# A change to a kernel

A Trainium2 kernel in Tile. Each change is traced through the code before it is run; then its result is given, and at the end why.

## The inputs

From the reference program:

~~~python
D_MODEL = 1024
BATCH = 1
SEQ = 1024
DEPTH = 1
CHUNK = 64
N_MEM = 256
NORM_EPS = 1e-6
RW_HEAD = 64
RW_HEADS = D_MODEL // RW_HEAD
RW_WIDTH = RW_HEADS * RW_HEAD
RW_DECAY_RANK = 64
RW_ICLR_RANK = 64
RW_GATE_RANK = 160
RW_LN_EPS = 64e-5
RW_COLS = 3 * RW_WIDTH + RW_DECAY_RANK + RW_ICLR_RANK + RW_GATE_RANK
RW_SPLITS = (RW_WIDTH, 2 * RW_WIDTH, 3 * RW_WIDTH,
             3 * RW_WIDTH + RW_DECAY_RANK,
             3 * RW_WIDTH + RW_DECAY_RANK + RW_ICLR_RANK)
HG_KEY = 128
HG_HEADS = D_MODEL // HG_KEY
HG_VAL = D_MODEL // HG_HEADS
HG_WIDTH = HG_HEADS * HG_KEY
HG_VWIDTH = HG_HEADS * HG_VAL
HG_COLS = 2 * HG_WIDTH + 2 * HG_VWIDTH
HG_SPLITS = (HG_WIDTH, 2 * HG_WIDTH, 2 * HG_WIDTH + HG_VWIDTH)
GATE_COLS = 2 * D_MODEL
IN_COLS = RW_COLS + HG_COLS + GATE_COLS
XA_HEADS = 4
XA_HEAD = D_MODEL // XA_HEADS
D_FF = ((8 * D_MODEL + 3 * 256 - 1) // (3 * 256)) * 256
kernel_name = 'rwkv7_hgrn2_griffin_merge_block'
_drawn_inputs = setup_inputs
def setup_inputs(seed: int = 0) -> dict:
    key = jax.random.key(seed)
    ks = iter(jax.random.split(key, 32))
    L, D = DEPTH, D_MODEL
    def nrm(shape, scale):
        return scale * jax.random.normal(next(ks), shape, jnp.float32)
    def gain(shape):
        return 1.0 + nrm(shape, 0.02)
    return {
        'x': nrm((BATCH, SEQ, D), 1.0),
        'mem': nrm((BATCH, N_MEM, D), 1.0),
        'norm_mix_g': gain((L, D)),
        'w_in': nrm((L, D, IN_COLS), D ** -0.5),
        'rw_mu': jax.random.uniform(next(ks), (L, RW_COLS), jnp.float32),
        'rw_w0': -1.0 + nrm((L, RW_WIDTH), 0.5),
        'rw_w2': nrm((L, RW_DECAY_RANK, RW_WIDTH), 0.5 * RW_DECAY_RANK ** -0.5),
        'rw_a0': nrm((L, RW_WIDTH), 0.1),
        'rw_a2': nrm((L, RW_ICLR_RANK, RW_WIDTH), 0.5 * RW_ICLR_RANK ** -0.5),
        'rw_g2': nrm((L, RW_GATE_RANK, RW_WIDTH), RW_GATE_RANK ** -0.5),
        'rw_k_k': 0.85 + nrm((L, RW_WIDTH), 0.02),
        'rw_k_a': gain((L, RW_WIDTH)),
        'rw_r_k': nrm((L, RW_HEADS, RW_HEAD), 0.1),
        'rw_ln_w': gain((L, RW_WIDTH)),
        'rw_ln_b': nrm((L, RW_WIDTH), 0.02),
        'hg_lb_logits': nrm((L + 1, HG_WIDTH), 0.5),
        'hg_norm_g': gain((L, HG_VAL)),
        'w_out': nrm((L, D, D), D ** -0.5),
        'norm_xa_g': gain((L, D)),
        'norm_mem_g': gain((L, D)),
        'xa_wq': nrm((L, D, D), D ** -0.5),
        'xa_wk': nrm((L, D, D), D ** -0.5),
        'xa_wv': nrm((L, D, D), D ** -0.5),
        'xa_wo': nrm((L, D, D), D ** -0.5),
        'norm_ffn_g': gain((L, D)),
        'ffn_w1': nrm((L, D, D_FF), D ** -0.5),
        'ffn_w3': nrm((L, D, D_FF), D ** -0.5),
        'ffn_w2': nrm((L, D_FF, D), D_FF ** -0.5),
        'norm_final_g': gain((D,)),
    }
def setup_inputs(seed=0):
    import zlib
    import numpy as np
    out = dict(_drawn_inputs(seed))
    spreads = {}
    factors = {'norm_mix_g': 3.561,
     'rw_w2': 2.93,
     'rw_a0': 3.72,
     'rw_k_k': 64.0,
     'rw_k_a': 8.0,
     'rw_ln_w': 64.0,
     'rw_ln_b': 64.0,
     'hg_lb_logits': 2.853,
     'hg_norm_g': 21.666,
     'norm_xa_g': 8.0,
     'norm_mem_g': 8.0,
     'norm_ffn_g': 22.387,
     'norm_final_g': 7.475}
    for name, (base, spread) in spreads.items():
        noise = np.random.default_rng([zlib.crc32(name.encode()), seed]).standard_normal(out[name].shape)
        drawn = base * np.exp(spread * noise) if base else spread * noise
        out[name] = __import__('jax').numpy.asarray(drawn.astype(out[name].dtype))
    for name, factor in factors.items():
        out[name] = (out[name] * factor).astype(out[name].dtype)
    return out
~~~

## The kernel

This version passes the check below. Parts that the changes do not touch are left out, as marked.

~~~python
import math
from contextlib import ExitStack
import concourse.bass as bass
import concourse.tile as tile
from concourse import mybir
from concourse.masks import make_identity
from concourse._compat import with_exitstack
F32 = mybir.dt.float32
F32R = mybir.dt.float32r
AF = mybir.ActivationFunctionType
ALU = mybir.AluOpType
AX = mybir.AxisListType
PSUM = bass.MemoryType.PSUM
DRAM = bass.MemoryType.DRAM
P = 128
D = 1024
S = 1024
KT = D // P
HALF = 512
NHALF = S // HALF
EPS = 1e-6
RW_LN_EPS = 64e-5
# ... lines 23 to 25 left out
HGC = 4096
@with_exitstack
def tile_trunk(ctx, tc, x, mem, norm_mix_g, w_in, rw_mu, rw_w0, rw_w2, rw_a0, rw_a2, rw_g2,
# ... lines 29 to 34 left out
    const = ctx.enter_context(tc.tile_pool(name="const", bufs=1))
# ... lines 36 to 41 left out
    nhalf = const.tile([P, 8], F32, name="nhalf")
# ... lines 43 to 54 left out
        at = 0
# ... lines 56 to 100 left out
    def rstd(dst, ss, tmp, n, inv, eps):
        nc.vector.tensor_scalar(tmp, ss, inv, eps, op0=ALU.mult, op1=ALU.add)
        nc.gpsimd.tensor_tensor(dst, tmp, nhalf[:, 0:n], op=ALU.pow)
    def split(hi, lo, src, hi_eng="act", lo_eng="pool"):
        if hi_eng == "act":
            nc.scalar.activation(hi, src, AF.Copy)
        else:
            nc.vector.tensor_copy(hi, src)
        e = nc.gpsimd if lo_eng == "pool" else nc.vector
        e.tensor_tensor(lo, src, hi.bitcast(F32), op=ALU.subtract)
    def load_split(pool, src, k0, n, hi, lo, step, bufs, alt=False, **eng):
# ... lines 112 to 114 left out
            raw = pool.tile([P, step, n], F32, tag="wraw", name="wraw", bufs=bufs)
# ... lines 116 to 123 left out
    def normalize(src, pool, junk=None):
# ... lines 125 to 127 left out
            junk = pool.tile([P, D], mybir.dt.bfloat16, tag="junk", name="junk", bufs=1)
# ... lines 129 to 133 left out
    def transpose_split(src, g, hi, lo, tsl, psp, tag="tr", k0=0, kn=KT):
# ... lines 135 to 158 left out
    vd_ = scratch("v_d", [S, D])
# ... lines 160 to 173 left out
    wpool = mix.enter_context(tpool(name="w_in", bufs=2))
    def load_w(col, n=P):
        hi = wpool.tile([P, KT, P], F32R, tag="whi", name="whi")
        lo = wpool.tile([P, KT, P], F32R, tag="wlo", name="wlo")
# ... lines 178 to 180 left out
    C = 128
    rst = const.tile([P, HALF], mybir.dt.bfloat16, name="rst128")
# ... lines 183 to 195 left out
        same = {}
# ... lines 197 to 213 left out
        nc.vector.tensor_tensor(diff, same[4], same[32], op=ALU.subtract)
# ... lines 215 to 226 left out
    def rw_prep(rctx):
        cp = rctx.enter_context(tpool(name="rp_c", bufs=1))
        fp = rctx.enter_context(tpool(name="rp_f", bufs=2))
# ... lines 230 to 283 left out
        def factors(j, h, tiles):
# ... lines 285 to 287 left out
            T = lambda name: fp.tile([P, HALF], F32, tag="tmp", name=name, bufs=9)
# ... lines 289 to 311 left out
            BK = fp.tile([P, 8, 2, 64], F32, tag="BK", name="BK")
# ... lines 313 to 352 left out
        with tpool(name="a0", bufs=2) as a0:
            flat = lambda t: t.rearrange("p c t -> p (c t)")
            bk = [flat(fp.tile([P, 8, P], F32, tag="BK", name="tok")) for _ in range(2)]
# ... lines 356 to 360 left out
            junk = vz[1][:, 0:HALF].bitcast(mybir.dt.bfloat16)
# ... lines 362 to 383 left out
            ms = [flat(fp.tile([P, 8, P], F32, tag="BK", name="tok")) for _ in range(NMT)]
# ... lines 385 to 406 left out
        for t, n in ((0, 128), (1, 32)):
# ... lines 408 to 411 left out
                w = tuple(wpool.tile([P, KT, P], F32R, tag=tg, name=tg) for tg in ("whi", "wlo"))
# ... lines 413 to 417 left out
            for h in range(NHALF):
# ... lines 419 to 422 left out
                if t == 0:
                    split(sh[:, hs], sl_[:, hs], xg)
                else:
                    nc.scalar.activation(sh[0:m, hs], xg[0:m, :], AF.Copy)
                    nc.vector.tensor_tensor(sh[32:64, hs], xg[32:64, :], sh[32:64, hs].bitcast(F32), op=ALU.subtract)
            sg.append((sh, sl_))
        next(pending.pop(0), None)
        for c in range(2):
            cs = slice(c * HALF, (c + 1) * HALF)
            raw = fp.tile([P, HALF], F32, tag="k", name="g2r", bufs=4)
            nc.sync.dma_start(out=raw, in_=rw_g2[0, 0:128, cs])
            gh = fp.tile([P, HALF], F32R, tag="g2h", name="g2h", bufs=1)
            gl = fp.tile([P, HALF], F32R, tag="g2l", name="g2l", bufs=1)
            split(gh, gl, raw)
            raw = fp.tile([P, HALF], F32, tag="k", name="g2r", bufs=4)
            for a in range(3):
                nc.sync.dma_start(out=raw[32 * a:32 * a + 32, :], in_=rw_g2[0, 128:160, cs])
            g3 = fp.tile([P, HALF], F32R, tag="g2s", name="g2s", bufs=1)
            nc.scalar.activation(g3[0:96, :], raw[0:96, :], AF.Copy)
            nc.vector.tensor_tensor(g3[64:96, :], raw[64:96, :], g3[64:96, :].bitcast(F32), op=ALU.subtract)
            for jj in range(4):
                fs = slice(jj * P, (jj + 1) * P)
                for h in range(NHALF):
# ... lines 446 to 450 left out
                    nc.scalar.activation(gt, ps, AF.Copy)
# ... lines 452 to 454 left out
    def mixing(mctx):
        cp = mctx.enter_context(tpool(name="mx_c", bufs=1))
        fp = mctx.enter_context(tpool(name="rc_f", bufs=1))
        jp = mctx.enter_context(tpool(name="rc_j", bufs=2))
# ... lines 459 to 464 left out
        H = [slice(64 * hh, 64 * hh + 64) for hh in range(2)]
        sc = gp.tile([P, 4, C], F32, name="sc")
        nc.gpsimd.memset(sc, 0.0)
        ARs = [cp.tile([P, 8, 4, 64], F32, name=f"AR{i}") for i in range(2)]
        for t in ARs:
            for hh in range(2):
                nc.gpsimd.memset(t[H[1 - hh], :, 1 + hh, :], 0.0)
        U = cp.tile([P, 8, 64], F32, name="U")
# ... lines 473 to 486 stand in the diff
            if r is None:
# ... lines 488 to 498 stand in the diff
                    return False
                locks.add(lock)
                return True
            return f
        NJ = 2 * (S // P)
# ... lines 504 to 527 stand in the diff
                    nc.sync.dma_start(out=AR[H[hh], c::2, 2 * hh:2 * hh + 2, :].rearrange("p j a t -> p j (a t)"),
                                      in_=ard[j0:j0 + 4, h, H[hh], c0 + c, :].rearrange("j p t -> p j t"))
            BK = fp.tile([P, 8, P], F32, tag="BK", name="BK")
            nc.sync.dma_start(out=BK.rearrange("p (j c) t -> p j (c t)", c=2),
# ... lines 532 to 538 stand in the diff
                pscs = [pw.tile([P, 4, 2, 64], F32, tag="w", name=f"psc{hh}") for hh in range(2)]
                for e in range(c4.start, c4.stop):
                    for hh in range(2):
                        nc.tensor.matmul(pscs[hh][:, e - c4.start, :, :].rearrange("p a t -> p (a t)"), BK[H[hh], e, :],
                                         AR[H[hh], e, 2 * hh:2 * hh + 2, :].rearrange("p a t -> p (a t)"),
                                         start=True, stop=True)
                for hh in range(2):
                    hs, ks_, psc = H[hh], H[1 - hh], pscs[hh]
# ... lines 547 to 572 stand in the diff
            Af = Aq.rearrange("p s t -> p (s t)")
            nc.vector.tensor_tensor(x, A2[:, :, 1, :], Af[:, 1:1024:66].unsqueeze(2).to_broadcast([P, 16, 32]),
                                    op=ALU.mult)
# ... lines 576 to 582 stand in the diff
                    pr = fp.tile([P, 8, 2, 32], F32, tag="pr", name="pr")
                    nc.vector.tensor_tensor(
# ... lines 585 to 597 stand in the diff
                    y1, y2 = slice(64 * hh, 64 * hh + 32), slice(64 * hh + 32, 64 * hh + 64)
                    nc.tensor.matmul(py[y2, e, :], BS[y1, e, 32:64], TT[y1, e, :], start=True, stop=True,
                                     tile_position=(y1.start, y2.start))
            flags.add(("py", n))
            Y = fp.tile([P, 8, 32], F32, tag="pr", name="Y")
            for hh in range(2):
                y2 = slice(64 * hh + 32, 64 * hh + 64)
                nc.scalar.activation(Y[y2], py[y2], AF.Copy)
            for d in (1, 0):
# ... lines 607 to 613 stand in the diff
                for hh in range(2):
                    y1, y2 = slice(64 * hh, 64 * hh + 32), slice(64 * hh + 32, 64 * hh + 64)
                    nc.tensor.matmul(pu[y1, e, :], Y[y2, e, :], U[y2, e, 32:64], start=True, stop=True,
                                     tile_position=(y2.start, y1.start))
            for hh in range(2):
                y1 = slice(64 * hh, 64 * hh + 32)
# ... lines 620 to 628 stand in the diff
                        for hh in range(2):
                            nc.vector.memset(Z[H[hh], 0::2, hh, :], 0.0)
                last = i == 7 and c == 1
                eL = eLall[:, j0:j0 + 4, h, c0 + c:c0 + c + 1].to_broadcast([P, 4, 64])
                for jj in range(4):
                    for hh in range(2):
                        nc.tensor.matmul(pr[H[hh], jj, :], AR[:, 2 * jj + c, 3 * hh, :], Z[:, 2 * jj + c, hh, :],
                                         start=True, stop=True)
                R = fp.tile([P, 4, 64], F32, tag="R", name="R")
                nc.scalar.activation(R, pr, AF.Copy)
                for jj in range(4):
                    for hh in range(2):
                        nc.tensor.matmul(po[H[c], jj, hh, :], AR[:, 2 * jj + c, 1 + hh, :],
                                         Z[:, 2 * jj + c, hh, :], start=jj + hh == 0, stop=False)
                if not last:
                    Se = fp.tile([P, 4, 64], F32, tag="Se", name="Se")
# ... lines 645 to 658 stand in the diff
                            nc.tensor.matmul(pS[H[hh], jj, :], BKTs[n][:, 2 * jj + c, H[hh]], Z[:, 2 * jj + c, hh, :],
                                             start=True, stop=True)
                for jj in range(4):
                    for hh in range(2):
                        nc.tensor.matmul(po[H[c], jj, hh, :], SR[:, 2 * jj + c, hh, :], Z[:, 2 * jj + c, hh, :],
                                         start=False, stop=jj + hh == 4)
                if not last:
                    Sx = fp.tile([P, 4, 64], F32, tag="Sx", name="Sx")
                    nc.vector.tensor_tensor(Sx, pS, eL, op=ALU.mult)
                    to = Z[:, 1::2, :, :] if c == 0 else states[n + 1][:, 0::2, :, :]
# ... lines 669 to 674 stand in the diff
            b8 = lambda n: st[:, n, :].unsqueeze(2).to_broadcast([P, 8, 64])
            nc.vector.tensor_reduce(st[:, 0, :].unsqueeze(2), o8, axis=AX.X, op=ALU.add)
# ... lines 677 to 700 stand in the diff
                for j in range(j0, j0 + 4):
                    ready(j, h, "a")
        parts = {}
        def ready(j, h, what):
# ... lines 705 to 731 stand in the diff
        TD = lambda name: gp.tile([P, HALF], F32, tag="td", name=name, bufs=3)
        B2 = lambda name: gp.tile([P, HALF], F32, tag=name, name=name, bufs=2)
        M_ = lambda name: gp.tile([P, HALF], F32, tag="m", name=name, bufs=4)
        act = nc.scalar.activation
        NU = KT
        HEAD = 48
        hstate = {}
        cs = [slice(c * C, (c + 1) * C) for c in range(4)]
        X = [{} for _ in range(NU)]
# ... lines 741 to 780 stand in the diff
                pt = pw.tile([P, 4, P], F32, tag="w", name="piv")
                for i in range(4):
# ... lines 783 to 847 stand in the diff
            khT = gp.tile([P, 4, C], F32, tag="khT", name="khT")
            act(khT, pkh, AF.Copy)
            psA = pw.tile([P, 4, C], F32, tag="w", name="psA")
            for c in range(4):
                nc.tensor.matmul(psA[:, c, :], kb[:, cs[c]], qb[:, cs[c]], start=True, stop=True)
            for hh in (64, 32):
                for c in range(4):
                    for o in range(0, C, 2 * hh):
                        a = c * C + o
                        nc.tensor.matmul(psA[o:o + hh, c, o + hh:o + 2 * hh], M[hh][:, a:a + hh],
# ... lines 858 to 873 stand in the diff
            for c in range(nS):
                nc.tensor.matmul(pS[:, c, :], khT[:, c, :], iv[:, 4 * h + c, :], start=True, stop=True)
            S0 = [None if h == 0 else hstate["S"]]
            for c in range(nS):
                Sn = gp.tile([P, C], F32, tag="S", name="Sh", bufs=5)
                if S0[-1] is None:
                    nc.vector.tensor_copy(Sn, pS[:, c, :])
                else:
# ... lines 882 to 888 stand in the diff
                if S0[c] is not None:
# ... lines 890 to 915 stand in the diff
            col = units[2 * c][0]
            hi = wpool.tile([P, KT, P], F32R, tag="whi", name="whi")
            lo = wpool.tile([P, KT, P], F32R, tag="wlo", name="wlo")
# ... lines 919 to 970 stand in the diff
    h1d = dram.tile([S, D], F32, name="h1_d")
    h2d = dram.tile([S, D], F32, name="h2_d")
    FF = ffn_w1.shape[2]
    FT = FF // P
    act1 = ctx.enter_context(tpool(name="act1", bufs=1))
    def act(pool):
        return tuple(pool.tile([P, KT, HALF], F32R, tag=n, name=n) for n in ("ah", "al"))
    def attention_block(xctx):
# ... lines 979 to 989 left out
        W = 256
        def load_w(src, col, lo_eng=None):
            s3 = src[0, :, col:col + W].rearrange("(k p) c -> p k c", p=P)
            w = []
            for k in range(0, KT, 2):
                raw = rp.tile([P, 2, W], F32, tag="wraw", name="wraw")
                nc.sync.dma_start(out=raw, in_=s3[:, k:k + 2, :])
                hi, lo = (wp.tile([P, 2, W], F32R, tag=n, name=n) for n in ("whi", "wlo"))
                split(hi, lo, raw, lo_eng=lo_eng or ("pool", "dve")[k // 2 % 2])
                w += [(hi[:, n, :], lo[:, n, :]) for n in range(2)]
            return w
        Kh = kp.tile([P, KT, NM], F32R, name="Kh")
        Kl = kp.tile([P, KT, NM], F32R, name="Kl")
        Vh = vp.tile([P, NMT, D], F32R, name="Vh")
        Vl = vp.tile([P, NMT, D], F32R, name="Vl")
# ... lines 1005 to 1010 left out
        mT = [[mT[e][k // 4][:, k % 4, :] for k in range(KT)] for e in range(2)]
        for c in range(D // W):
            w = w0 if c == 0 else load_w(xa_wk, c * W)
            for t in range(2):
                ps = pp.tile([P, HALF], F32, tag="proj", name="pk")
                for k in range(KT):
                    mm3(ps[:, 0:NM], w[k][0][:, t * P:(t + 1) * P], w[k][1][:, t * P:(t + 1) * P],
                        mT[0][k], mT[1][k], k == 0, k == KT - 1)
# ... lines 1019 to 1049 left out
        for h in range(NHALF):
            a = act((act0, act1)[h])
            for k in range(KT):
                raw = hp.tile([P, HALF], F32, tag="h", name="yraw")
# ... lines 1054 to 1067 left out
        def weights(h, hd):
            w = load_w(xa_wq, hd * HD)
            qh = hp.tile([P, 2, HALF], F32R, tag="h", name="qh")
            ql = hp.tile([P, 2, HALF], F32R, tag="h", name="ql")
            for t in range(2):
                ps = pp.tile([P, HALF], F32, tag="proj", name="pq")
                for k in range(KT):
                    mm3(ps, w[k][0][:, t * P:(t + 1) * P], w[k][1][:, t * P:(t + 1) * P],
                        xaT[h][0][:, k, :], xaT[h][1][:, k, :], k == 0, k == KT - 1)
                nc.scalar.activation(qh[:, t, :], ps, AF.Copy)
                nc.vector.tensor_tensor(ql[:, t, :], ps, qh[:, t, :].bitcast(F32), op=ALU.subtract)
                yield
            p = hp.tile([P, 4, NM], F32, tag="h", name="p")
            st = sp.tile([P, 3, 4], F32, tag="sm", name="sm")
            for i2 in range(2):
                ps = px.tile([P, 2, NM], F32, tag="x", name="psc")
                for n in range(2):
                    ts_ = slice((2 * i2 + n) * P, (2 * i2 + n + 1) * P)
                    for t in range(2):
                        mm3(ps[:, n, :], qh[:, t, ts_], ql[:, t, ts_], Kh[:, 2 * hd + t, :], Kl[:, 2 * hd + t, :],
                            t == 0, t == 1)
                mx = st[:, 0, 2 * i2:2 * i2 + 2]
                nc.vector.tensor_reduce(mx.unsqueeze(2), ps, axis=AX.X, op=ALU.max)
                nc.vector.tensor_scalar(mx, mx, -1.0 / 16, None, op0=ALU.mult)
                for n in range(2):
                    i = 2 * i2 + n
                    nc.scalar.activation(p[:, i, :], ps[:, n, :], AF.Exp, scale=1.0 / 16, bias=st[:, 0, i:i + 1],
                                         accum_out=st[:, 1, i:i + 1])
            nc.vector.reciprocal(st[:, 2, :], st[:, 1, :])
            for i in range(4):
                nc.vector.tensor_scalar(p[:, i, :], p[:, i, :], st[:, 2, i:i + 1], None, op0=ALU.mult)
            yield p
# ... lines 1100 to 1145 left out
    fp = ctx.enter_context(tpool(name="f_f", bufs=1))
# ... lines 1147 to 1152 left out
    def load_w13(src, col):
        hi = wp.tile([P, KT, P], F32R, tag="whi", name="whi")
        lo = wp.tile([P, KT, P], F32R, tag="wlo", name="wlo")
# ... lines 1156 to 1167 left out
    ILAST = 3
    for h in range(NHALF):
# ... lines 1170 to 1188 left out
        for c in range(2):
            cs = slice(c * HALF, (c + 1) * HALF)
            acc = [pw.tile([P, HALF], F32, tag=f"acc{i}", name=f"acc{i}") for i in range(4)]
            w2 = {}
            for f in range(FT):
                raw = wp.tile([P, HALF], F32, tag="wraw", name="w2raw")
# ... lines 1195 to 1197 left out
                if f < FT - ILAST:
                    steps = [(i, f) for i in range(4)]
                elif f == FT - 1:
                    steps = [(i, g) for i in range(4) for g in range(FT - ILAST, FT)]
                else:
                    steps = []
# ... lines 1204 to 1216 left out
            for i in range(4):
# ... lines 1218 to 1220 left out
                junk = sp.tile([P, HALF], mybir.dt.bfloat16, tag="junkf", name="junkf", bufs=1)
# ... lines 1222 to 1251 left out
~~~

## The check

Each version is built for the chip and then run in the instruction-level simulator with its race detector on. The run must end, and the outputs must be finite and agree with the reference within bounds. A version can fail by a data race, a semaphore race, a deadlock, NaN or inf, wrong values, a read of memory that it has not written, or a refusal by the build. The simulator fills memory that was never written with NaN and refuses most reads of bytes that still belong to an earlier tile. Tile gives a tile its slot at its first write; tiles of one tag take their slots in the order in which the code first writes them, while other ready work may be reordered; a deadlock over slots is found when the kernel is built. The race detector takes semaphore waits and drains, with what follows from them, as order. Queue order serves between TensorE's matmuls and transposes, except in the row-tile case below; on another engine it does not order a compute instruction's write after an earlier compute instruction's read, whatever the distance. It also counts as data races, when nothing orders them, two engines on one PSUM bank and 32-partition quadrant, reads included; two matmuls from different row tiles of one tiling mode into one bank and quadrant; and two Pool instructions in which different Q7 cores both read or both write the same 16 partitions, the cores being counted from each operand's start partition. A wait on an engine's compute instruction covers its earlier compute instructions. Most reads of SBUF or PSUM bytes last written under another tensor's name are refused, padding included.

## Change 1, to the kernel above

~~~diff
--- before.py
+++ after.py
@@ -473,14 +473,15 @@
         for hh in range(2):
             nc.gpsimd.memset(U[64 * hh + 32:64 * hh + 64, :, 0:32], 0.0)
         cm = pc.tile([P, 2, 4, 64], F32, name="cm")
-        now, at = -12, 0
+        slot, at, clock = -12, 0, 0.0
+        SLOT = 1.37
         procs = []
         locks, flags = set(), set()
-        def pe(slot=0, after=1, cond=None):
-            return True, slot, after, cond
-        def on(slot=0, after=1, cond=None):
-            return False, slot, after, cond
-        def start(gen, prio=0):
+        def pe(took, after=1.6, first=-99, cond=None):
+            return took, after, first, cond
+        def on(after=1.3, first=-99, cond=None):
+            return 0, after, first, cond
+        def start(gen, prio=0.0):
             resume([prio, len(procs), gen, None])
         def resume(p):
             r = next(p[2], None)
@@ -488,11 +489,11 @@
                 if p in procs:
                     procs.remove(p)
                 return
-            p[3] = (r[0], max(r[1], now + r[2]), r[3])
+            p[3] = (r[0], clock + r[0] * 0 + r[1], r[2], r[3])
             if p not in procs:
                 procs.append(p)
         def due(p):
-            return p[3][1] <= now and (p[3][2] is None or p[3][2]())
+            return p[3][1] <= clock and p[3][2] <= slot and (p[3][3] is None or p[3][3]())
         def free(lock):
             def f():
                 if lock in locks:
@@ -504,24 +505,21 @@
         PERIOD = 21
         steps = [0] * (NJ + 2)
         states, BKTs = {}, {}
-        loaded = set()
         lnws = {}
         def bkt(n, o, BK):
             BKT = BKTs[n] = jp.tile([P, 8, P], F32, tag="BKT", name="BKT")
             for q in range(2):
-                yield pe(o + 8 + 4 * q)
+                yield pe(0.5, 1.0, o + 8 + 4 * q)
                 pbk = pw.tile([P, 4, P], F32, tag="w", name="pbk")
                 for e in range(4):
                     nc.tensor.transpose(pbk[:, e, :], BK[:, 4 * q + e, :], ident)
                 nc.scalar.activation(BKT[:, 4 * q:4 * q + 4, :], pbk, AF.Copy)
-            loaded.remove(n)
+            locks.remove("BK")
         def job(n):
             o = PERIOD * n
             j0, h, i, c0 = 4 * (n // 8), n % 8 // 4, n % 8, 2 * (n % 4)
-            if n >= 2:
-                yield on(o - 8, 0, lambda: steps[n - 2] >= 4)
-            yield on(0, 0, lambda: not loaded)
-            loaded.add(n)
+            yield on(0, o - 8, lambda: n < 2 or steps[n - 2] >= 4)
+            yield on(0, -99, free("BK"))
             AR = ARs[n % 2]
             for hh in range(2):
                 for c in range(2):
@@ -532,7 +530,8 @@
                               in_=bkd[j0:j0 + 4, h, :, c0:c0 + 2, :].rearrange("j p c t -> p j (c t)"))
             m = lambda rows, e: keep[rows, e, :].unsqueeze(1).to_broadcast([rows.stop - rows.start, 4, 64])
             for b, c4 in enumerate((slice(0, 4), slice(4, 8))):
-                yield pe(o + 1 + 3 * b, 2, lambda: (n < 2 or steps[n - 2] >= 6) and (n < 1 or ("py", n - 1) in flags))
+                yield pe(1.3, 3.5, o + 1 + 3 * b,
+                         lambda: (n < 2 or steps[n - 2] >= 6) and (n < 1 or ("py", n - 1) in flags))
                 if b == 0:
                     SR = jp.tile([P, 8, 2, 64], F32, tag="SR", name="SR")
                     BS = fp.tile([P, 8, 64], F32, tag="BS", name="BS")
@@ -547,26 +546,22 @@
                     nc.vector.tensor_tensor(BS[hs, c4, :], psc[hs, :, hh, :], m(hs, 0), op=ALU.mult)
                     nc.vector.tensor_tensor(AR[ks_, c4, 3 * hh, :], psc[ks_, :, hh, :], m(ks_, 0), op=ALU.mult)
                     nc.vector.tensor_tensor(SR[:, c4, hh, :], psc[:, :, 1 - hh, :], m(slice(0, P), 1), op=ALU.mult)
+            yield on(2.5)
             Ad = dram.tile([32, 32, 32], F32, tag="Ad", name="Ad", bufs=2)
             for d in range(2):
                 for hh in range(2):
                     r0 = 64 * hh + 32 * d
                     nc.sync.dma_start(out=Ad[2 * hh + d::4, :, :].rearrange("c s t -> s c t"),
                                       in_=BS[r0:r0 + 32, :, 32 * d:32 * d + 32])
-            yield on(0, 2)
+            start(bkt(n, o, BK), 0.5)
+            yield on(3.0)
             Aq = fp.tile([P, 32, 32], F32, tag="Aq", name="Aq")
             nc.sync.dma_start(out=Aq.rearrange("p s t -> p (s t)"),
                               in_=Ad.rearrange("b s t -> b (s t)").unsqueeze(0).to_broadcast([4, 32, 1024]))
             Tq = fp.tile([P, 8, 32], F32, tag="Tq", name="Tq")
             nc.sync.dma_start(out=Tq.rearrange("p c t -> p (c t)"),
                               in_=eye_d.unsqueeze(1).to_broadcast([4, 32, 256]))
-            start(bkt(n, o, BK), 0)
-            Z = states[n] = jp.tile([P, 8, 2, 64], F32, tag="Z", name="Z")
-            v5 = vd_[i * P:(i + 1) * P, j0 * P:(j0 + 4) * P].rearrange("(c p) (j q f) -> p j c q f", p=64, q=2, f=64)
-            for hh in range(2):
-                for c in range(2):
-                    nc.sync.dma_start(out=Z[H[1 - hh], c::2, hh, :], in_=v5[:, :, c, hh, :])
-            yield on(o + 9, 0, lambda: n < 1 or ("pu", n - 1) in flags)
+            yield on(3.0, -99, lambda: n < 1 or ("pu", n - 1) in flags)
             pr = fp.tile([P, 8, 2, 32], F32, tag="pr", name="pr")
             A2 = Aq.rearrange("p (m r) t -> p m r t", r=2)
             x = pr.rearrange("p c r s -> p (c r s)").rearrange("p (m t) -> p m t", t=32)
@@ -576,7 +571,7 @@
             nc.vector.tensor_tensor(A2[:, :, 0, :], A2[:, :, 0, :], x, op=ALU.add)
             nc.gpsimd.memset(Af[:, 0:1024:33], 1.0)
             for k, ms in enumerate(((15, 14, 13), (12, 11), (10, 9), (8, 7), (6,), (5,), (4,), (3,), (2,), (1,), (0,))):
-                yield on(o + 10 + k)
+                yield on(1.6)
                 for mm in ms:
                     s, i0 = 2 * mm, mm // 2
                     ni, nt = 8 - i0, 32 - s
@@ -585,13 +580,21 @@
                         pr[:, 0:ni, :, 0:nt], Tq[:, i0:, s:].unsqueeze(2).to_broadcast([P, ni, 2, nt]),
                         Aq[:, s:s + 2, s:].unsqueeze(1).to_broadcast([P, ni, 2, nt]), op=ALU.mult)
                     nc.vector.tensor_reduce(Tq[:, i0:, s:s + 2].unsqueeze(3), pr[:, 0:ni, :, 0:nt], axis=AX.X, op=ALU.add)
+                if k == 5:
+                    Z = states[n] = jp.tile([P, 8, 2, 64], F32, tag="Z", name="Z")
+                    v5 = vd_[i * P:(i + 1) * P, j0 * P:(j0 + 4) * P].rearrange("(c p) (j q f) -> p j c q f", p=64, q=2,
+                                                                              f=64)
+                    for hh in range(2):
+                        for c in range(2):
+                            nc.sync.dma_start(out=Z[H[1 - hh], c::2, hh, :], in_=v5[:, :, c, hh, :])
+            yield on(0.9)
             Td = dram.tile([P, 8, 32], F32, tag="Td", name="Td", bufs=2)
             nc.sync.dma_start(out=Td.rearrange("(q i g) e t -> g e q i t", q=4, g=4).rearrange("g e q i t -> (g e) (q i) t"),
                               in_=Tq.rearrange("p i t -> p (i t)"))
-            yield on()
+            yield on(2.6)
             TT = fp.tile([P, 8, 32], F32, tag="TT", name="TT")
             nc.sync.dma_start(out=TT, in_=Td)
-            yield pe(0, 3, lambda: n == 0 or steps[n - 1] >= 5)
+            yield pe(0.8, 3.4, -99, lambda: n == 0 or steps[n - 1] >= 5)
             py = pw.tile([P, 8, 32], F32, tag="w", name="py")
             for e in range(8):
                 for hh in range(2):
@@ -607,7 +610,7 @@
                 for hh in range(2):
                     r0 = 64 * hh + 32 * d
                     nc.vector.transpose(U[r0:r0 + 32, :, 32 * d:32 * d + 32], TT[r0:r0 + 32, :, :])
-            yield pe(o + 26, 2)
+            yield pe(0.8, 2.8)
             flags.add(("pu", n))
             pu = pw.tile([P, 8, 32], F32, tag="w", name="pu")
             for e in range(8):
@@ -620,9 +623,8 @@
                 nc.scalar.activation(U[y1, :, 32:64], pu[y1], AF.Copy)
             po = None
             pr, pa, pS = cm[:, 0, :, :], cm[:, 1, :, :], cm[:, 0, :, :]
-            o += 24
             for c in range(2):
-                yield pe(o + 11 * c, 2, lambda: n == 0 or steps[n - 1] >= 7)
+                yield pe(1.6, 0 if c == 0 else 3.2, o + (25, 35)[c], lambda: n == 0 or steps[n - 1] >= 7)
                 if c == 0:
                     po = po_.tile([P, 4, 2, 64], F32, tag="o", name="po")
                     if i == 0:
@@ -645,14 +647,14 @@
                     for hh in range(2):
                         nc.gpsimd.tensor_tensor(Se[H[hh]], Z[H[hh], c::2, hh, :], eL[H[hh]], op=ALU.mult)
                 steps[n] += 1
-                yield pe(o + 11 * c + 4 - c, 2)
+                yield pe(0.8, 2.4, o + (28, 38)[c])
                 for jj in range(4):
                     for hh in range(2):
                         nc.tensor.matmul(pa[H[hh], jj, :], U[H[hh], 2 * jj + c, :], R[H[hh], jj, :], start=True, stop=True)
                 for hh in range(2):
                     nc.scalar.activation(Z[H[hh], c::2, hh, :], pa[H[hh]], AF.Copy)
                 steps[n] += 1
-                yield pe(o + 11 * c + 7 - c, 2)
+                yield pe(1.5, 2.8, o + (31, 41)[c], lambda: c == 0 or last or n + 1 in states)
                 if not last:
                     for jj in range(4):
                         for hh in range(2):
@@ -669,6 +671,7 @@
                     for hh in range(2):
                         nc.vector.tensor_tensor(to[H[hh], :, hh, :], Sx[H[hh]], Se[H[hh]], op=ALU.add)
                 steps[n] += 1
+            yield on(1.0)
             st = fp.tile([P, 4, 8], F32, tag="st", name="st", bufs=2)
             xc = fp.tile([P, 8, 64], F32, tag="xc", name="xc")
             o8 = po.rearrange("p i h v -> p (i h) v")
@@ -677,24 +680,29 @@
             nc.vector.tensor_scalar(st[:, 0, :], st[:, 0, :], 1.0 / 64, None, op0=ALU.mult)
             nc.vector.tensor_tensor(xc, o8, b8(0), op=ALU.subtract)
             steps[n] += 1
-            yield on(0, 0, free("zb"))
+            yield on(0, -99, free("zb"))
             if i == 0:
                 lnws[0] = fp.tile([P, HALF], F32, tag="lnw", name="lnw")
                 nc.sync.dma_start(out=lnws[0], in_=rw_ln_w[0, j0 * P:(j0 + 4) * P].partition_broadcast(P))
             lnw = lnws[0]
             zb = fp.tile([P, HALF], F32, tag="zb", name="zb")
             nc.sync.dma_start(out=zb, in_=zd[i * P:(i + 1) * P, j0 * P:(j0 + 4) * P])
-            for e in range(8):
-                junk = fp.tile([P, 64], mybir.dt.bfloat16, tag="junk", name="junk")
-                nc.scalar.activation(junk, xc[:, e, :], AF.Square, accum_out=st[:, 1, e:e + 1])
-            yield on(0, 2)
-            rstd(st[:, 3, :], st[:, 1, :], st[:, 2, :], 8, 1.0 / 64, RW_LN_EPS)
+            for q in range(2):
+                yield on(1.7)
+                for e in range(4 * q, 4 * q + 4):
+                    junk = fp.tile([P, 64], mybir.dt.bfloat16, tag="junk", name="junk")
+                    nc.scalar.activation(junk, xc[:, e, :], AF.Square, accum_out=st[:, 1, e:e + 1])
+            yield on(2.0)
+            nc.vector.tensor_scalar(st[:, 2, :], st[:, 1, :], 1.0 / 64, RW_LN_EPS, op0=ALU.mult, op1=ALU.add)
+            yield on(0.4)
+            nc.gpsimd.tensor_tensor(st[:, 3, :], st[:, 2, :], nhalf[:, 0:8], op=ALU.pow)
             nc.gpsimd.tensor_tensor(xc, xc, b8(3), op=ALU.mult)
-            yield on(0, 2)
+            yield on(2.0)
             xf = xc.rearrange("p e v -> p (e v)")
             nc.gpsimd.tensor_tensor(xf, xf, lnw, op=ALU.mult)
+            yield on(1.4)
             nc.gpsimd.tensor_tensor(xf, xf, zb, op=ALU.add)
-            yield on()
+            yield on(1.8)
             nc.sync.dma_start(out=yad[i * P:(i + 1) * P, j0 * P:(j0 + 4) * P], in_=xf)
             locks.remove("zb")
             if i % 4 == 3:
@@ -705,27 +713,28 @@
             d = parts.setdefault((j, h), set())
             d.add(what)
             if len(d) == 3:
-                start(merge(j, h), 4)
+                start(merge(j, h), 6.0)
         def spill(j, h, what, t):
             nc.sync.dma_start(out=(sad if what == "s" else sbd)[j, h], in_=t)
             ready(j, h, what)
         def merge(j, h):
-            yield on(0, 3, free("merge"))
-            yield on(0, 0, free("zb"))
+            yield on(4.0, -99, free("merge"))
+            yield on(0, -99, free("zb"))
             ya = fp.tile([P, 4, P], F32, tag="zb", name="mya")
             y = fp.tile([P, HALF], F32, tag="msa", name="msa")
             yb = fp.tile([P, HALF], F32, tag="msb", name="msb")
             nc.sync.dma_start(out=ya, in_=tok3(yad, h, j * P, P))
             nc.sync.dma_start(out=y, in_=sad[j, h])
             nc.sync.dma_start(out=yb, in_=sbd[j, h])
-            yield pe(0, 3)
+            yield pe(0.5, 5.0)
             pt = pw.tile([P, 4, P], F32, tag="w", name="pya")
             for i in range(4):
                 nc.tensor.transpose(pt[:, i, :], ya[:, i, :], ident)
             nc.vector.tensor_tensor(y, pt.rearrange("p i t -> p (i t)"), y, op=ALU.mult)
-            nc.gpsimd.tensor_tensor(y, y, yb, op=ALU.add)
             locks.remove("zb")
             yield on()
+            nc.gpsimd.tensor_tensor(y, y, yb, op=ALU.add)
+            yield on(1.8)
             nc.sync.dma_start(out=yd[j, h], in_=y)
             locks.remove("merge")
         T = lambda name: gp.tile([P, HALF], F32, tag="t", name=name, bufs=2)
@@ -741,40 +750,49 @@
         def ev_k(j, h, ps):
             k, b = X[j]["k", h], X[j]["b", h] = B2("k"), B2("b")
             act(k, ps, AF.Sigmoid)
+            yield on()
             nc.vector.tensor_scalar(k, k, vd(OM_LB, j), vd(LB, j), op0=ALU.mult, op1=ALU.add)
             nc.vector.tensor_scalar(b, k, 1e-18, None, op0=ALU.max)
+            flags.add(("k", j, h))
         def ev_q(j, h, ps):
             t = TD("sgq")
             q = X[j]["q", h] = B2("q")
             act(t, ps, AF.Sigmoid)
+            yield on()
             nc.vector.tensor_tensor(q, ps, t, op=ALU.mult)
+            flags.add(("q", j, h))
         def ev_s(j, h, ps):
             t = TD("sgs")
             s = X[j]["sb", h] = B2("sb")
             act(t, ps, AF.Sigmoid)
+            yield on()
             nc.vector.tensor_tensor(s, ps, t, op=ALU.mult)
         def ev_g(j, h, ps):
             t, s = TD("sgg"), X[j]["sb", h]
             act(t, ps, AF.Sigmoid)
+            yield on()
             nc.gpsimd.tensor_tensor(s, s, t, op=ALU.mult)
+            flags.add(("sb", j, h))
         def ev(name):
             def f(j, h, ps):
                 t = X[j][name, h] = TD(name)
                 act(t, ps, AF.Copy)
+                yield on()
+                flags.add((name, j, h))
             return f
         def logs(j):
-            yield on(HEAD * j + 16, 0, lambda: ("ev_q", j, 1) in flags)
+            yield on(0, HEAD * j + 16, lambda: all((n, j, h) in flags for n in "kq" for h in range(NHALF)))
             for h in range(NHALF):
-                k, b = X[j]["k", h], X[j]["b", h]
-                act(b, b, AF.Ln)
-                nc.gpsimd.tensor_scalar(k, k, -1.0, 1.0, op0=ALU.mult, op1=ALU.add)
-            nc.vector.tensor_tensor_scan(X[j]["b", 0], rst, X[j]["b", 0], 0.0, op0=ALU.mult, op1=ALU.add)
-            yield on()
-            nc.vector.tensor_tensor_scan(X[j]["b", 1], rst, X[j]["b", 1], 0.0, op0=ALU.mult, op1=ALU.add)
-            flags.add(("logs", j))
+                act(X[j]["b", h], X[j]["b", h], AF.Ln)
+                nc.gpsimd.tensor_scalar(X[j]["k", h], X[j]["k", h], -1.0, 1.0, op0=ALU.mult, op1=ALU.add)
+            for h in range(NHALF):
+                yield on(2.6 if h == 0 else 1.3)
+                nc.vector.tensor_tensor_scan(X[j]["b", h], rst, X[j]["b", h], 0.0, op0=ALU.mult, op1=ALU.add)
+                flags.add(("b", j, h))
         def ivt(j):
             for h in range(NHALF):
-                yield pe(HEAD * j + 21 + 4 * h, 0, lambda: ("it", h) in X[j] and hstate.get("done", 0) >= NHALF * j)
+                yield pe(0.5, 0, HEAD * j + 21 + 4 * h,
+                         lambda: ("it", j, h) in flags and hstate.get("done", 0) >= NHALF * j)
                 if h == 0:
                     iv = X[j]["iv"] = gp.tile([P, 8, P], F32, tag="iv", name="iv")
                 it = X[j]["it", h]
@@ -783,65 +801,69 @@
                     nc.tensor.transpose(pt[:, i, :], it[:, i * P:(i + 1) * P], ident)
                 act(iv[:, 4 * h:4 * h + 4, :], pt, AF.Copy)
         def gate_a(j):
-            yield on(HEAD * j + 51, 0, lambda: ("sa", 1) in X[j])
+            yield on(0, HEAD * j + 50, lambda: ("sa", j, 1) in flags)
             g = TD("g")
             nc.sync.dma_start(out=g, in_=gd[j, 0])
-            yield on()
+            yield on(2.6)
             for h in range(NHALF):
                 act(X[j]["sa", h], X[j]["sa", h], AF.Sigmoid)
             for h in range(NHALF):
-                yield on(0, 1)
+                yield on(1.6)
                 t = X[j]["sa", h]
                 nc.gpsimd.tensor_tensor(t, t, g, op=ALU.mult)
-                yield on()
+                yield on(1.6)
                 spill(j, h, "s", t)
                 if h == 0:
-                    yield on(0, 2)
+                    yield on(2.6)
                     g = TD("g")
                     nc.sync.dma_start(out=g, in_=gd[j, 1])
-                    yield on()
+                    yield on(1.6)
         def hgrn(j, h):
             s0 = HEAD * j + (18 if h == 0 else 30 if j == NU - 1 else 40)
-            yield on(s0, 0, lambda: hstate.get("done", 0) == NHALF * j + h and ("logs", j) in flags)
+            yield on(1.3, s0, lambda: hstate.get("done", 0) == NHALF * j + h and ("b", j, h) in flags)
             b, k, q = (X[j][n, h] for n in "bkq")
             eb = T("eb")
             act(eb, b, AF.Exp)
+            kh = T("kh")
+            for c in range(4):
+                act(kh[:, cs[c]], b[:, cs[c]], AF.Exp, scale=-1.0, bias=b[:, c * C + C - 1:c * C + C])
+            yield on()
             el = gp.tile([P, 4], F32, tag="el", name="el", bufs=2)
             nc.gpsimd.tensor_copy(el, eb[:, C - 1::C])
             qe = gp.tile([P, HALF], F32, tag="qe", name="qe")
             nc.gpsimd.tensor_tensor(qe, q, eb, op=ALU.mult)
-            kh = T("kh")
-            for c in range(4):
-                act(kh[:, cs[c]], b[:, cs[c]], AF.Exp, scale=-1.0, bias=b[:, c * C + C - 1:c * C + C])
-            nc.vector.tensor_tensor(kh, kh, k, op=ALU.mult)
-            yield on()
             b4 = b.rearrange("p (n t) -> p n t", t=4)
             d = T("d")
             nc.vector.tensor_tensor(d.rearrange("p (n t) -> p n t", t=4), b4,
                                     b4[:, :, 1:2].to_broadcast([P, HALF // 4, 4]), op=ALU.subtract)
+            yield on()
             qb, kb = M_("qb"), M_("kb")
             act(qb, d, AF.Exp)
             act(kb, d, AF.Exp, scale=-1.0)
-            nc.vector.tensor_tensor(qb, qb, q, op=ALU.mult)
-            nc.gpsimd.tensor_tensor(kb, kb, k, op=ALU.mult)
+            nc.vector.tensor_tensor(kh, kh, k, op=ALU.mult)
             def level(n, hh):
                 blk = lambda ap: ap.rearrange("p (n t) -> p n t", t=2 * hh)
                 nb = HALF // (2 * hh)
-                m = M_(f"m{hh}")
+                m = M[hh] = M_(f"m{hh}")
                 b3, m3, k3, q3 = blk(b), blk(m), blk(k), blk(q)
                 ref = b3[:, :, hh - 1:hh].to_broadcast([P, nb, hh])
                 e1, e2 = (nc.vector, nc.gpsimd) if n % 2 else (nc.gpsimd, nc.vector)
                 e1.tensor_tensor(m3[:, :, 0:hh], ref, b3[:, :, 0:hh], op=ALU.subtract)
                 e2.tensor_tensor(m3[:, :, hh:], b3[:, :, hh:], ref, op=ALU.subtract)
+                yield on()
                 act(m, m, AF.Exp)
+                yield on()
                 e1.tensor_tensor(m3[:, :, 0:hh], m3[:, :, 0:hh], k3[:, :, 0:hh], op=ALU.mult)
                 e2.tensor_tensor(m3[:, :, hh:], m3[:, :, hh:], q3[:, :, hh:], op=ALU.mult)
-                return m
+                flags.add(("m", j, h, hh))
             M = {}
+            yield on(1.9)
+            nc.vector.tensor_tensor(qb, qb, q, op=ALU.mult)
+            nc.gpsimd.tensor_tensor(kb, kb, k, op=ALU.mult)
             for n, hh in enumerate((64, 32)):
-                yield on()
-                M[hh] = level(n, hh)
-            yield pe(0, 2)
+                start(level(n, hh), 2.0)
+                yield on(1.6)
+            yield pe(2.5, 2.0, -99, lambda: ("m", j, h, 32) in flags)
             pkh = pw.tile([P, 4, C], F32, tag="w", name="pkh")
             for c in range(4):
                 nc.tensor.transpose(pkh[:, c, :], kh[:, cs[c]], ident)
@@ -858,16 +880,16 @@
                                          M[hh][:, a + hh:a + 2 * hh], start=True, stop=True)
             nc.vector.copy_predicated(sc, mk[0].unsqueeze(1).to_broadcast([P, 4, C]), psA)
             for n, hh in enumerate((16, 8, 4)):
-                yield on()
-                M[hh] = level(n, hh)
+                yield on(1.6)
+                start(level(n, hh), 2.0)
             flags.add(("free", j, h))
             for hh in (16, 8, 4):
-                yield pe()
+                yield pe(0.95, 1.6, -99, lambda: ("m", j, h, hh) in flags)
                 psl = pw.tile([P, 4, C], F32, tag="w", name="psl")
                 for c in range(4):
                     nc.tensor.matmul(psl[:, c, :], M[hh][:, cs[c]], M[hh][:, cs[c]], start=True, stop=True)
                 nc.vector.copy_predicated(sc, mk[hh].unsqueeze(1).to_broadcast([P, 4, C]), psl)
-            yield pe()
+            yield pe(0.95)
             iv = X[j]["iv"]
             pS = pw.tile([P, 4, C], F32, tag="w", name="pSh")
             nS = 3 if h == NHALF - 1 else 4
@@ -882,7 +904,7 @@
                     nc.vector.scalar_tensor_tensor(Sn, S0[-1], el[:, c:c + 1], pS[:, c, :], op0=ALU.mult, op1=ALU.add)
                 S0.append(Sn)
             hstate["S"] = S0[-1]
-            yield pe(0, 3)
+            yield pe(1.8, 3.6)
             po = ph.tile([P, 4, C], F32, tag="o", name="poh")
             for c in range(4):
                 nc.tensor.matmul(po[:, c, :], sc[:, c, :], iv[:, 4 * h + c, :], start=True, stop=S0[c] is None)
@@ -890,26 +912,28 @@
                     nc.tensor.matmul(po[:, c, :], qe[:, cs[c]], S0[c], start=False, stop=True)
             hstate["done"] = NHALF * j + h + 1
             st = gp.tile([P, 3, 4], F32, tag="sth", name="sth", bufs=2)
+            yield on()
             for c in range(4):
                 junk = gp.tile([P, C], mybir.dt.bfloat16, tag="junkh", name="junkh")
                 act(junk, po[:, c, :], AF.Square, accum_out=st[:, 0, c:c + 1])
-            yield on()
-            rstd(st[:, 2, :], st[:, 0, :], st[:, 1, :], 4, 1.0 / C, EPS)
-            yield on()
+            yield on(2.2)
+            nc.vector.tensor_scalar(st[:, 1, :], st[:, 0, :], 1.0 / C, EPS, op0=ALU.mult, op1=ALU.add)
+            yield on(0.4)
+            nc.gpsimd.tensor_tensor(st[:, 2, :], st[:, 1, :], nhalf[:, 0:4], op=ALU.pow)
+            yield on(1.6)
             y = gp.tile([P, 4, C], F32, tag="yn", name="yn")
             nc.vector.tensor_tensor(y, po, st[:, 2, :].unsqueeze(2).to_broadcast([P, 4, C]), op=ALU.mult)
-            yield pe(0, 2, lambda: ("ev_g", j, h) in flags)
+            yield pe(0.5, 2.0, -99, lambda: ("sb", j, h) in flags)
             pt = pw.tile([P, 4, C], F32, tag="w", name="pyb")
             for c in range(4):
                 nc.tensor.transpose(pt[:, c, :], y[:, c, :], ident)
             sb = X[j]["sb", h]
             nc.vector.scalar_tensor_tensor(sb, pt.rearrange("p c t -> p (c t)"), gnc, sb, op0=ALU.mult, op1=ALU.mult)
-            yield on()
+            yield on(1.8)
             spill(j, h, "b", sb)
         units = []
         for j in range(NU):
-            for col, f in ((D, ev_k), (0, ev_q), (2 * D, ev("it")), (3 * D, ev_s), (HGC + D, ev_g),
-                           (HGC, ev("sa"))):
+            for col, f in ((D, ev_k), (0, ev_q), (2 * D, ev("it")), (3 * D, ev_s), (HGC + D, ev_g), (HGC, ev("sa"))):
                 units += [(RWC + col + j * P, j, h, f) for h in range(NHALF)]
         W = {}
         def weights(c):
@@ -919,52 +943,58 @@
             W[c] = hi, lo
             s3 = w_in[0, :, col:col + P].rearrange("(k p) c -> p k c", p=P)
             raws = []
-            yield on(8 * c - 13, 0, free("raw"))
+            yield on(0, 8 * c - 13, free("raw"))
             for k in (0, 4):
                 raws.append(wpool.tile([P, 4, P], F32, tag="wraw", name="wraw", bufs=2))
                 nc.sync.dma_start(out=raws[-1], in_=s3[:, k:k + 4, :])
             for k in (0, 4):
-                yield on(8 * c - 8 + k // 2, 2, lambda: at >= 8 * c - 8)
-                split(hi[:, k:k + 4, :], lo[:, k:k + 4, :], raws[k // 4])
-            yield on(0, 2)
+                yield on(3.0 if k == 0 else 1.6, 8 * c - 8 + k // 2, lambda: at >= 8 * c - 8)
+                act(hi[:, k:k + 4, :], raws[k // 4], AF.Copy)
+                yield on(0.7)
+                nc.gpsimd.tensor_tensor(lo[:, k:k + 4, :], raws[k // 4], hi[:, k:k + 4, :].bitcast(F32), op=ALU.subtract)
+            flags.add(("w", c))
+            yield on(2.0)
             locks.remove("raw")
         with tc.manual_schedule(engines=ORDERED):
             for c in range(2):
-                start(weights(c), 5)
+                start(weights(c), 5.0)
             for n in range(NJ):
-                start(job(n), 0)
+                start(job(n), 0.0)
             for j in range(NU):
-                start(logs(j), 2)
-                start(ivt(j), 2)
+                start(logs(j), 2.0)
+                start(ivt(j), 2.0)
                 for h in range(NHALF):
-                    start(hgrn(j, h), 2)
-                start(gate_a(j), 3)
+                    start(hgrn(j, h), 2.0)
+                start(gate_a(j), 3.0)
             while procs or at < 4 * len(units):
                 u, quarter = divmod(at, 4)
-                ready_ = sorted((p for p in procs if p[3][0] and p[3][1] <= now), key=lambda p: (p[3][1] + 2 * p[0], p[1]))
-                p = next((p for p in ready_ if due(p)), None)
+                waiting = sorted((p for p in procs if p[3][0]), key=lambda p: (p[3][1] + 2 * p[0], p[1]))
+                p = next((p for p in waiting if due(p)), None)
                 if p is not None:
+                    clock += p[3][0]
                     resume(p)
-                if now >= 0 and u < len(units):
+                idle = True
+                if slot >= 0 and u < len(units):
                     col, j, h, f = units[u]
-                    if quarter < 3 or f is not ev_k or j == 0 or ("free", j - 1, h) in flags:
+                    if ("w", u // 2) in flags and (quarter < 3 or f is not ev_k or j == 0 or ("free", j - 1, h) in flags):
+                        idle = False
                         if quarter == 0:
                             if h == 0 and u // 2 + 2 < len(units) // 2:
-                                start(weights(u // 2 + 2), 5)
+                                start(weights(u // 2 + 2), 5.0)
                             running = pp.tile([P, HALF], F32, tag="proj", name="pproj")
                         w = W[u // 2]
                         sl = slice(h * HALF, (h + 1) * HALF)
                         for k in range(2 * quarter, 2 * quarter + 2):
                             mm3(running, w[0][:, k, :], w[1][:, k, :], uh[:, k, sl], ul[:, k, sl], k == 0, k == KT - 1)
+                        at += 1
                         if quarter == 3:
-                            f(j, h, running)
-                            flags.add((f.__name__, j, h))
-                        at += 1
-                for p in list(procs):
+                            start(f(j, h, running), -1.0)
+                for p in sorted(procs, key=lambda p: p[1]):
                     if p in procs and not p[3][0] and due(p):
                         resume(p)
-                now += 1
-                assert now < 1000, [(p[0], p[1], p[3][:2]) for p in procs]
+                slot += 1
+                clock += SLOT
+                assert slot < 1000, [(p[0], p[1], p[3][:3]) for p in procs]
     with ExitStack() as mctx:
         mixing(mctx)
     mix.close()
~~~

### Trace

1. Hunks in order.
- Scheduler: `now` becomes `slot` plus a float `clock`. `pe(took, after, first, cond)` and `on(after, first, cond)` replace the old pair, and `due` tests both counters.
- `bkt`/`job`: `loaded` becomes the lock "BK". `Z` is written at k == 5 (tag "Z", 2 bufs). `bkt` is started earlier, and waits are re-timed.
- Job tail: the `rstd` call is inlined (DVE, then Pool with `nhalf[:, 0:8]`), and the Squares are split in two. `merge`: the Pool add moves past the zb release.
- `ev_*`: these become generators, started with `start(f(j, h, running), -1.0)`, with flags "k", "q", "sb", "it", "sa".
- `logs`, `ivt`, `gate_a` (50 for 51): re-keyed to those flags.
- `hgrn`: `level` becomes a separate generator with tag "m" (4 bufs). Flag ("free", j, h) still follows the last level loop.
- `weights`: gets a ("w", c) flag. Main loop: a projection quarter needs that flag.

2. Scheduler arithmetic. `resume` stores `clock + r[0] * 0 + r[1]`, so `took` only advances the clock when the entry is served. The last line of a slot adds 1.37, so an `on()` of 1.3 costs one slot. An `on(1.6)` costs two, or one if a TensorE entry adds 0.23 or more between. The bound of 1000 slots is far off: 12 units × 4 quarters × 8 = 384, and 21 × 16 = 336. `idle` is unused. This part holds.

3. Can `Z` be read before it exists? Job n writes `to = states[n + 1][...]` at c == 1, now under `c == 0 or last or n + 1 in states`. `last` is set earlier in the same trip. Job n's own Z is created at k == 5, before its c loop. Z reuses the slot of n-2, whose final Z matmuls precede `steps[n - 2]` = 6, and the psc condition requires 6. The first trip with i == 0 still memsets `Z[H[hh], 0::2, hh, :]`, and the other halves come from the `vd_` DMAs. Closed.

4. Is BK protected? `locks.remove("BK")` follows both transpose groups in `bkt`. The next `free("BK")` therefore passes after every BK read has been emitted, the psc matmuls included, since `bkt` starts after them. U: job n rewrites it after `steps[n - 1] >= 5`, and the c == 1 `pa` matmuls that read U are what bring the count to 5. Both hold.

5. `pow` operands: `st[:, 2, :]` (in `hgrn`, `st[:, 1, :]`) is written by DVE and read by Pool in SBUF, with `nhalf` sliced to 8 or 4. This is the same pair `rstd` emitted, and no PSUM operand reaches Pool. `merge` adds two SBUF tiles on Pool. Legal.

6. Weights: hi/lo of chunk c are written once `at >= 8 * c - 8`, when chunk c-2 (quarters 8c-16 to 8c-9) has been emitted, so two slots suffice. For c = 2: act at slot 9, subtract 10, second act 12, flag 13, needed at 16. The projection thus does not stall on "w", and `at` equals `slot` until something else stalls it.

7. TD tag, three slots: sa0, sa1, g, then g2, which takes sa0's slot. Would `sgq` of the next j come before g2? `gate_a` starts at relative slot 50. Waits of 2.6, 1.6, 1.6, 2.6 cost at most two slots each, so g2 is emitted by 58. ev_q for h = 0 fires at at = 48 + 11 = 59. One slot of margin, which holds.

8. Buffers k, b, q have two slots each, one per half. ev_k of (j+1, h) takes the slot of (j, h). Its guard is `quarter < 3 or f is not ev_k or j == 0 or ("free", j - 1, h) in flags`. Does "free" still follow the last read of k? The code is:
`start(level(n, hh), 2.0)` and after the loop `flags.add(("free", j, h))`.
`start` runs `level` only to its first yield, the two subtractions that read b. Then come `yield on()`, `act(m, m, AF.Exp)`, `yield on()`, and only then `e1.tensor_tensor(m3[:, :, 0:hh], m3[:, :, 0:hh], k3[:, :, 0:hh], op=ALU.mult)`. For hh = 4, n = 2, e1 is Pool. If "free" is set in slot s, the Exp is emitted in s+1 and the read of k in s+2. The flag is early by two slots.

9. What if ev_k fires at s+1? The TensorE part of a slot precedes the `on` loop, so `act(k, ps, AF.Sigmoid)` is emitted in s+1 ahead of `act(m, m, AF.Exp)`. The new k needs the old k's slot, whose release needs the Pool multiply, which needs the Exp. The Trainium skill gives ScalarE a strict FIFO queue, and `manual_schedule(engines=ORDERED)` appears to keep code order; the contents of ORDERED are left out. With ScalarE in it, Sigmoid waits for multiply, multiply for Exp, and Exp sits behind Sigmoid: a cycle. At s+2 the Exp is already ahead and no cycle forms.

10. Does the schedule reach s+1? ev_k of (1, 1) is unit 13, quarter 3, at slot 55. If s is 54 or later, it fires exactly at s+1, held by the flag or arriving there. `hgrn(0, 0)`: logs at 16 or 17, "b" near 18 or 19, start a near 19. Minimum path to "free": a+1, a+2, a+3 (1.9), a+4, a+5, TensorE at a+7 (needs the m32 flag of a+6), then levels at a+8, a+9, a+10. Each 1.9 or 1.6 wait may add a slot, so s lies between a+10 and about a+15. After s, three psl entries at s+2, s+4, s+6, then pS at s+8 and po at s+10 or s+11. With a = 19, "done" becomes 1 around 40 to 44, and `hgrn(0, 1)` starts there (its floor is 40).

11. So for h = 1, a is about 40 to 44 and s about 50 to 58. The value 54 lies inside that range, and the same phase recurs for j = 1 to 6 with different job activity. A stall at one j would shift `at` later, but the first stall itself is the s+1 case. For h = 0, s is near 32 against ev_k at 51, so that half is clear.

12. Other uses of "m": m16, m8, m4 reuse qb, kb, m64, whose readers (psA and the hh loop) are emitted before level 16 starts. Each psl waits for its own ("m", j, h, hh), and `hh` is the live loop value when tested. "done" follows all of them, so the next hgrn's qb cannot overtake. These close.

13. Weighing. Data values and first writes close throughout, and the moved Z, the TD order and the weight slots hold. The one open fault is the "free" flag set before level 4 has emitted its Exp and its read of k. Whenever the projection is held by that flag, ScalarE gets the new Sigmoid ahead of the Exp it depends on, a slot cycle that the build would find. The estimated slots make this more likely than not across seven chances; the doubt is the exact slot count and ORDERED. The forecast is a deadlock.

Verdict before the run: it deadlocks (chance of passing: 39 in 100).

### Result

The version deadlocked.

~~~text
DeadlockException: Deadlock detected!
Tile wraw_5022 (needed by I-5023, InstDMACopy from kernel.py::949) is waiting for a slot of tag 'wraw' (without tag= or offset=, a tile's tag is its name) of pool 'w_in' (bufs=2); all of that tag's slots are held by wraw_4748, wraw_4750.
Tile k_4898 (needed by I-4900, InstActivation from kernel.py::752) is waiting for a slot of tag 'k' (without tag= or offset=, a tile's tag is its name) of pool 'hg_f' (bufs=2); all of that tag's slots are held by k_3833, k_4653.
Tile psc1_4980 (needed by I-4982, InstMatmult from kernel.py::541) is waiting for a slot of tag 'w' of pool 'mx_pw' (bufs=3); all of that tag's slots are held by psc0_4979, psl_4966, pu_4904.
If the tiles on a line above must be live at the same time, raise bufs= for their tag or give some of them another tag.
  line 1278, in kernel: with _tile.TileContext(nc) as tc:
~~~

## Trying a fix

Steps 8 and 9 found this fault. k_4898, needed by the Sigmoid at line 752, finds both "k" slots held by k_3833 and k_4653. The "free" flag precedes the last level's Exp and k read. psl_4966 and pu_4904 likely wait behind that Sigmoid.

~~~diff
--- before.py
+++ after.py
@@ -883,5 +883,4 @@
                 yield on(1.6)
                 start(level(n, hh), 2.0)
-            flags.add(("free", j, h))
             for hh in (16, 8, 4):
                 yield pe(0.95, 1.6, -99, lambda: ("m", j, h, hh) in flags)
@@ -977,5 +976,5 @@
                 if slot >= 0 and u < len(units):
                     col, j, h, f = units[u]
-                    if ("w", u // 2) in flags and (quarter < 3 or f is not ev_k or j == 0 or ("free", j - 1, h) in flags):
+                    if ("w", u // 2) in flags and (quarter < 3 or f is not ev_k or j == 0 or ("m", j - 1, h, 4) in flags):
                         idle = False
                         if quarter == 0:
~~~

The flag ("m", j, h, 4) is set only after level 4 has emitted both multiplies, and levels 16 and 8 start earlier with equal waits, so every read of k precedes the new Sigmoid. The level generators never wait for the projection, so the guard opens. The projection may be held about two slots longer; the "sb" and "td" orders keep or gain margin. Slot timing of xc against the shared zb lock is the remaining doubt. Chance of passing: 79 in 100.

The patched version passed the check.

The run confirms that the moved release ends the deadlock; it was not run on a chip. The patch cures the fault for the check, keeping the rest of the change, and gives up the last projection quarter of `ev_k` in the slots between the old flag and `("m", j - 1, h, 4)`. It does not show how close the feared meeting of `xc` and the "zb" lock came. That `psl_4966` waits behind the Sigmoid is a guess: its own reader is the Vector `copy_predicated`.

## Why change 1 failed

A flag that lets a tile's slot be rewritten must at least follow the emission of whatever the last read of that tile needs from the in-order engine that rewrites it. A flag set after that read has been emitted does, as long as nothing that the read needs, a slot for its output included, waits for work emitted later. Before the change `level` was a plain function, so its Exp and both multiplies were emitted before `flags.add(("free", j, h))`. ScalarE's FIFO is in the Trainium skill; that the build keeps code order there rests on ORDERED, whose contents are left out.

On a chip. The build stops while the instructions are being ordered, so no program exists and nothing reaches a chip.

The trace in hindsight. Steps 8 and 9 decided it, and the passing run of the patched version bears them out. The recounts agree: unit 13 ends at slot 55, unit 12 at 51, seven values of `j` guarded. Step 9 rested on the contents of ORDERED; the deadlock and the pass support that guess. Step 11's range of 50 to 58 for the flag was an estimate; the message does not print which `j` met the case. Step 7 says that g2 takes sa0's slot, which the code does not fix: the first `g` is last read by the h = 0 multiply, before sa0's spill, so its slot can come free first. Nor was sa1's slot asked about, though no `td` line appears in the message and the patched version passed.

To carry over. When a function becomes a generator, check each flag set after it is started: does the flag still follow the last read it announces, or only the first yield? If the flag lets a tile's slot be rewritten on an in-order engine, look for that engine's own work ahead of the read.
